# A change to a kernel

A Trainium2 kernel in Tile for eight cores. Each change is traced through the code before it is run; then its result is given, and at the end why.

## The inputs

From the reference program:

~~~python
D_MODEL = 1024
BATCH = 1
SEQ = 1024
DEPTH = 1
HEAD_DIM = 64
N_HEADS_A = 8
N_HEADS_B = 8
N_KV_B = 2
GQA_GROUP = N_HEADS_B // N_KV_B
D_A = N_HEADS_A * HEAD_DIM
D_B = N_HEADS_B * HEAD_DIM
D_KV_B = N_KV_B * HEAD_DIM
D_MIX = D_A + D_B
SPLITS = (D_A, 2 * D_A, 3 * D_A, 4 * D_A, 4 * D_A + D_B, 4 * D_A + D_B + D_KV_B, 4 * D_A + D_B + 2 * D_KV_B)
D_IN = 4 * D_A + 2 * D_B + 2 * D_KV_B
DIL_PATTERNS = ((128, 1), (512, 4), (2048, 16))
BLOCK = 128
GRID_W = 64
ROPE_THETA = 10000.0
N_BUCKETS = 32
MAX_DISTANCE = 1024
PLE_DIM = 256
EPS = 1e-6
NEG_INF = -1e30
kernel_name = "hybrid_dilated_gqa2drope_encoder_layer"
_drawn_inputs = setup_float32
def setup_float32(seed: int = 0) -> dict:
    key = jax.random.key(0)
    ks = jax.random.split(key, 13)
    f32 = jnp.float32
    x = jax.random.normal(ks[0], (BATCH, SEQ, D_MODEL), f32)
    p = jax.random.normal(ks[1], (DEPTH, BATCH, SEQ, PLE_DIM), f32)
    ln_g = 1.0 + 0.02 * jax.random.normal(ks[2], (DEPTH, D_MODEL), f32)
    w_in = jax.random.normal(ks[3], (DEPTH, D_MODEL, D_IN), f32) * D_MODEL ** -0.5
    qn_a = 1.0 + 0.02 * jax.random.normal(ks[4], (DEPTH, HEAD_DIM), f32)
    kn_a = 1.0 + 0.02 * jax.random.normal(ks[5], (DEPTH, HEAD_DIM), f32)
    qn_b = 1.0 + 0.02 * jax.random.normal(ks[6], (DEPTH, HEAD_DIM), f32)
    kn_b = 1.0 + 0.02 * jax.random.normal(ks[7], (DEPTH, HEAD_DIM), f32)
    w_out = jax.random.normal(ks[8], (DEPTH, D_MIX, D_MODEL), f32) * D_MIX ** -0.5
    w_ple = jax.random.normal(ks[9], (DEPTH, PLE_DIM, D_MODEL), f32) * PLE_DIM ** -0.5
    w_pgate = jax.random.normal(ks[10], (DEPTH, D_MODEL, D_MODEL), f32) * D_MODEL ** -0.5
    rel_bias = 0.5 * jax.random.normal(ks[11], (N_BUCKETS, N_HEADS_A), f32)
    return {"x": x, "p": p, "ln_g": ln_g, "w_in": w_in, "qn_a": qn_a, "kn_a": kn_a,
            "qn_b": qn_b, "kn_b": kn_b, "w_out": w_out, "w_ple": w_ple,
            "w_pgate": w_pgate, "rel_bias": rel_bias}
def setup_float32(seed=0):
    import zlib
    import numpy as np
    out = dict(_drawn_inputs(seed))
    spreads = {}
    factors = {'ln_g': 8.0,
     'qn_a': 8.0,
     'kn_a': 8.0,
     'qn_b': 8.0,
     'kn_b': 8.0,
     'rel_bias': 2.916,
     'p': 3.567,
     'w_ple': 3.582,
     'w_pgate': 5.101}
    for name, (base, spread) in spreads.items():
        noise = np.random.default_rng([zlib.crc32(name.encode()), seed]).standard_normal(out[name].shape)
        drawn = base * np.exp(spread * noise) if base else spread * noise
        out[name] = __import__('jax').numpy.asarray(drawn.astype(out[name].dtype))
    for name, factor in factors.items():
        out[name] = (out[name] * factor).astype(out[name].dtype)
    return out
def setup_inputs():
    return {k: jnp.asarray(v).astype(jnp.bfloat16) for k, v in setup_float32(0).items()}
~~~

## The kernel

This version passes the check below. Lines that stand in the diff are not repeated here, as marked.

~~~python
import math
import numpy as np
from concourse import mybir, bass
from concourse.kernels.custom_comms.mesh import tile_mesh_alltoall_device, tile_mesh_allgather_device
# ... lines 5 to 21 stand in the diff
    large = 8 + (np.log(nf / np.float32(8)) / np.float32(math.log(1024 / 8)) * np.float32(8)).astype(np.int32)
# ... lines 23 to 50 stand in the diff
    eye = np.eye(128, dtype=np.float32)
# ... lines 52 to 316 stand in the diff
~~~

## The check

Each version is built for the chip and then run in the instruction-level simulator with its race detector on. The run must end, and the outputs must be finite and agree with the reference within bounds. A version can fail by a data race, a semaphore race, a deadlock, NaN or inf, wrong values, a read of memory that it has not written, or a refusal by the build. The simulator fills memory that was never written with NaN and refuses most reads of bytes that still belong to an earlier tile. Tile gives a tile its slot at its first write; tiles of one tag take their slots in the order in which the code first writes them, while other ready work may be reordered; a deadlock over slots is found when the kernel is built.

## Change 1, to the kernel above

~~~diff
--- before.py
+++ after.py
@@ -5,17 +5,16 @@
 F = mybir.ActivationFunctionType
 A = mybir.AluOpType
 X = mybir.AxisListType
+ET = mybir.EngineType
 BF = mybir.dt.bfloat16
 FH = mybir.dt.float16
 F32 = mybir.dt.float32
 CORES = ("core_a", "core_b", "hbm")
 EPS = 1e-6
 MASK = -60000.0
+GROUPS = [list(range(8))]
 def input_shard_spec():
-    return {
-        "rel_bias": (None, CORES),
-        "p": (None, None, CORES, None),
-    }
+    return {"rel_bias": (None, CORES)}
 def _bucket(rel):
     n = np.abs(rel)
     nf = np.maximum(n, 8).astype(np.float32)
@@ -23,28 +22,29 @@
     large = np.minimum(large, 15)
     return np.where(rel > 0, 16, 0) + np.where(n < 8, n, large)
 def _bias_const():
-    d = np.arange(-1023, 1025)
-    c = (np.abs(d) <= 64).astype(int) + ((d % 4 == 0) & (np.abs(d) <= 256)) + ((d % 16 == 0) & (np.abs(d) <= 1023))
-    oh = np.zeros((33, 2048), np.float32)
-    oh[_bucket(d), np.arange(2048)] = 1.0
-    oh[32] = np.where(c > 0, np.log(np.maximum(c, 1)), MASK)
-    both = np.zeros((33, 2, 2048), np.float32)
-    both[:, 0] = oh
-    both[:, 1, :2047] = oh[:, :2047][:, ::-1]
-    return both.reshape(33, 4096).astype(np.float16)
+    o = np.zeros((33, 4, 512), np.float32)
+    i = np.arange(512) - 255
+    for s in range(4):
+        d = i if s < 2 else -i
+        if s % 2 == 0:
+            c = (np.abs(d) <= 64).astype(int)
+        else:
+            c = (np.abs(d) <= 64).astype(int) + (d % 4 == 0)
+            d = 4 * d
+        o[_bucket(d), s, np.arange(512)] = 1.0
+        o[32, s] = np.where(c > 0, np.log(np.maximum(c, 1)), MASK)
+    return o.reshape(33, 2048).astype(np.float16)
 def _rope_const():
     n = 16
     inv = (10000.0 ** (-np.arange(n, dtype=np.float32) / n)).astype(np.float32)
     t = np.arange(1024)
     ang = np.concatenate([(t // 64)[:, None] * inv, (t % 64)[:, None] * inv], -1).astype(np.float32)
-    cos, sin = np.cos(ang), np.sin(ang)
-    C = np.repeat(cos, 2, -1)
-    S = np.stack([-sin, sin], -1).reshape(1024, 64)
-    out = np.stack([C, S], 1)
-    return out.reshape(8, 128, 2, 64).transpose(1, 2, 0, 3).reshape(128, 1024).astype(np.float16)
+    out = np.stack([np.cos(ang), np.sin(ang)], 1)
+    return out.reshape(8, 128, 2, 32).transpose(1, 2, 0, 3).reshape(128, 512).astype(np.float16)
 def kernel(tc, ins, outs):
     nc = tc.nc
     pid = nc.sync.partition_id()
+    pidv = nc.vector.partition_id()
     x = ins["x"][0]
     w = ins["w_in"][0]
     V, S, G, T = nc.vector, nc.scalar, nc.gpsimd, nc.tensor
@@ -52,265 +52,410 @@
     ident_c = nc.inline_tensor(np.concatenate([eye, eye[::-1]], 1).astype(np.float16), name="ident_c")
     rope_c = nc.inline_tensor(_rope_const(), name="rope_c")
     bias_c = nc.inline_tensor(_bias_const(), name="bias_c")
-    bvec_d = nc.dram_tensor("bvec_d", [2, 2048], FH)
+    bvec_d = nc.dram_tensor("bvec_d", [4, 512], FH)
+    v_d = nc.dram_tensor("v_d", [1024, 65], FH)
     with tc.sbuf_pool(name="cst", bufs=1) as cst, tc.sbuf_pool(name="wk", bufs=2) as wk, \
-            tc.psum_pool(name="pA", bufs=3) as pA, tc.psum_pool(name="pS", bufs=2) as pS:
+            tc.psum_pool(name="pA", bufs=3) as pA, tc.psum_pool(name="pS", bufs=2) as pS, \
+            tc.manual_schedule(engines={ET.PE, ET.Activation, ET.DVE, ET.SP}):
+        def big():
+            return pA.tile([128, 1024], F32, name="a")
         idj = cst.tile([128, 256], FH, name="idj")
-        nc.sync.dma_start(out=idj[:], in_=ident_c[:])
         ident, anti = idj[:, 0:128], idj[:, 128:256]
-        identb = cst.tile([128, 128], BF, name="identb")
-        V.tensor_copy(identb[:], ident)
         gl = cst.tile([8, 128], BF, name="gl")
-        nc.scalar.dma_start(out=gl[:], in_=ins["ln_g"][0].rearrange("(k p) -> k p", p=128))
-        xs = [None] * 8
+        xT = cst.tile([128, 2, 8, 512], BF, name="xT")
         wraw = cst.tile([128, 8, 8, 64], BF, name="wraw")
         wv = w.rearrange("(k p) n -> p k n", p=128)
         pidq = pid // 4
-        def load_x(i):
-            xs[i] = cst.tile([128, 1024], BF, name=f"x{i}")
-            nc.sync.dma_start(out=xs[i][:], in_=x[i * 128:(i + 1) * 128, :])
+        wsrc = [pid * 64, pid * 64 + 2048, pid * 64 + 512, pidq * 64 + 2560,
+                pid * 64 + 1024, pid * 64 + 1536, pidq * 64 + 2688, pid * 64 + 2816]
         def load_w(c):
-            for k in (2 * c, 2 * c + 1):
-                nc.sync.dma_start(out=wraw[:, k, 0:4, :],
-                                  in_=wv[:, k, 0:2048].rearrange("p (j c) -> p j c", j=4)[:, :, bass.ds(pid * 64, 64)])
-                nc.sync.dma_start(out=wraw[:, k, 5:7, :],
-                                  in_=wv[:, k, 2560:2816].rearrange("p (j c) -> p j c", j=2)[:, :, bass.ds(pidq * 64, 64)])
-            nc.sync.dma_start(out=wraw[:, 2 * c:2 * c + 2, 4, :], in_=wv[:, 2 * c:2 * c + 2, bass.ds(pid * 64 + 2048, 64)])
-            nc.sync.dma_start(out=wraw[:, 2 * c:2 * c + 2, 7, :], in_=wv[:, 2 * c:2 * c + 2, bass.ds(pid * 64 + 2816, 64)])
-        load_x(0)
-        for c in range(4):
+            ks = slice(4 * c, 4 * c + 4)
+            for j, off in enumerate(wsrc):
+                nc.sync.dma_start(out=wraw[:, ks, j, :], in_=wv[:, ks, bass.ds(off, 64)])
+        def load_x(h, k):
+            nc.sync.dma_start_transpose(out=xT[:, h, k, :], in_=x[h * 512:(h + 1) * 512, k * 128:(k + 1) * 128])
+        nc.sync.dma_start(out=gl[:], in_=ins["ln_g"][0].rearrange("(k p) -> k p", p=128))
+        nc.sync.dma_start(out=idj[:], in_=ident_c[:])
+        for c in range(2):
+            for k in range(4 * c, 4 * c + 4):
+                load_x(0, k)
             load_w(c)
-            load_x(c + 1)
-        for i in range(5, 8):
-            load_x(i)
-        bias_s = cst.tile([33, 4096], FH, name="bias_s")
-        nc.scalar.dma_start(out=bias_s[:], in_=bias_c[:])
-        rb = cst.tile([33, 1], FH, name="rb")
+        for k in range(8):
+            load_x(1, k)
+        rope = cst.tile([128, 2, 8, 32], FH, name="rope")
+        G.dma_start(out=rope[:].rearrange("p a b c -> p (a b c)"), in_=rope_c[:])
+        gbc = cst.tile([128, 2, 64], BF, name="gbc")
+        G.dma_start(out=gbc[:, 0, :], in_=ins["qn_b"][0:1, :].broadcast_to([128, 64]))
+        G.dma_start(out=gbc[:, 1, :], in_=ins["kn_b"][0:1, :].broadcast_to([128, 64]))
+        ga2 = cst.tile([64, 2], BF, name="ga2")
+        G.dma_start(out=ga2[:, 0:1], in_=ins["qn_a"][0:1, :].rearrange("a d -> d a"))
+        G.dma_start(out=ga2[:, 1:2], in_=ins["kn_a"][0:1, :].rearrange("a d -> d a"))
         rbb = cst.tile([32, 1], BF, name="rbb")
-        nc.scalar.dma_start(out=rbb[:], in_=ins["rel_bias"][:, :])
-        G.memset(rb[:], 1.0)
-        V.tensor_copy(rb[0:32, :], rbb[:])
-        rope = cst.tile([128, 2, 8, 64], FH, name="rope")
-        nc.scalar.dma_start(out=rope[:].rearrange("p a b c -> p (a b c)"), in_=rope_c[:])
-        gbc = cst.tile([128, 2, 64], BF, name="gbc")
-        nc.scalar.dma_start(out=gbc[:, 0, :], in_=ins["qn_b"][0:1, :].broadcast_to([128, 64]))
-        nc.scalar.dma_start(out=gbc[:, 1, :], in_=ins["kn_b"][0:1, :].broadcast_to([128, 64]))
-        ga2 = cst.tile([64, 2], BF, name="ga2")
-        nc.scalar.dma_start(out=ga2[:, 0:1], in_=ins["qn_a"][0:1, :].rearrange("a d -> d a"))
-        nc.scalar.dma_start(out=ga2[:, 1:2], in_=ins["kn_a"][0:1, :].rearrange("a d -> d a"))
-        gA = cst.tile([64, 1], F32, name="gA")
-        V.scalar_tensor_tensor(gA[:], ga2[:, 0:1], 0.125, ga2[:, 1:2], A.mult, A.mult)
+        G.dma_start(out=rbb[:], in_=ins["rel_bias"][:, :])
+        bias_s = cst.tile([33, 2048], FH, name="bias_s")
+        G.dma_start(out=bias_s[:], in_=bias_c[:])
+        wz = cst.tile([128, 512], BF, name="wz")
+        V.memset(wz[:], 0.0)
+        warm = big()
+        for i in range(10):
+            T.matmul(warm[:, 0:512], wz[:, 0:128], wz[:], start=True, stop=True)
+        identb = cst.tile([128, 128], BF, name="identb")
+        V.tensor_copy(identb[:], ident)
         lg = cst.tile([128, 8], F32, name="lg")
         lgp = pS.tile([128, 8], BF, name="s")
         T.transpose(lgp[:], gl[:], identb[0:8, 0:8])
         V.tensor_copy(lg[:], lgp[:])
-        wt = cst.tile([128, 8, 512], FH, name="wt")
-        for k in range(8):
-            (V if k % 2 else G).tensor_scalar(wt[:, k, :], wraw[:, k].rearrange("p a b -> p (a b)"), lg[:, k:k + 1], None, A.mult)
         gsc = cst.tile([128, 2, 64], F32, name="gsc")
         G.tensor_scalar(gsc[:, 0, :], gbc[:, 0, :], 0.125, None, A.mult)
         G.tensor_copy(gsc[:, 1, :], gbc[:, 1, :])
         gsw = cst.tile([128, 2, 64], F32, name="gsw")
         gv = gsc[:].rearrange("p a (b c) -> p (a b) c", c=2)
         gw = gsw[:].rearrange("p a (b c) -> p (a b) c", c=2)
-        G.tensor_copy(gw[:, :, 0:1], gv[:, :, 1:2])
+        G.tensor_scalar(gw[:, :, 0:1], gv[:, :, 1:2], -1.0, None, A.mult)
         G.tensor_copy(gw[:, :, 1:2], gv[:, :, 0:1])
         RC = cst.tile([128, 8, 2, 64], FH, name="RC")
         RS = cst.tile([128, 8, 2, 64], FH, name="RS")
         for j in range(2):
-            G.tensor_tensor(RC[:, :, j, :], rope[:, 0], gsc[:, j:j + 1, :].broadcast_to([128, 8, 64]), A.mult)
-            G.tensor_tensor(RS[:, :, j, :], rope[:, 1], gsw[:, j:j + 1, :].broadcast_to([128, 8, 64]), A.mult)
-        brow = cst.tile([1, 4096], FH, name="brow")
-        for j in range(4):
-            bp = pA.tile([128, 1024], F32, name="a")
-            for h in range(2):
-                T.matmul(bp[0:1, h * 512:(h + 1) * 512], rb[:], bias_s[:, j * 1024 + h * 512:j * 1024 + (h + 1) * 512], start=True, stop=True)
-            S.copy(brow[:, j * 1024:(j + 1) * 1024], bp[0:1, :])
-        nc.scalar.dma_start(out=bvec_d[:].rearrange("a b -> (a b)").unsqueeze(0), in_=brow[:])
-        strips = []
-        for a in range(2):
-            st = cst.tile([128, 1920], FH, name=f"strip{a}")
-            src = bvec_d[a:a + 1, 0:1920]
-            src = bass.AP(src.tensor, src.offset, [[1, 128], [1, 1920]])
-            nc.scalar.dma_start(out=st[:], in_=src)
-            strips.append(st)
+            for c in range(2):
+                for dst, tb, gg in ((RC, 0, gsc), (RS, 1, gsw)):
+                    d = dst[:, :, j, :].rearrange("p t (d c) -> p t d c", c=2)[:, :, :, c]
+                    g1 = gg[:, j:j + 1, :].rearrange("p o (d c) -> p o d c", c=2)[:, :, :, c]
+                    G.tensor_tensor(d, rope[:, tb], g1.broadcast_to([128, 8, 32]), A.mult)
         qA = cst.tile([128, 1024], FH, name="qA")
         kA = cst.tile([128, 1024], FH, name="kA")
         qB = cst.tile([128, 1024], FH, name="qB")
         kB = cst.tile([128, 1024], FH, name="kB")
+        vg = cst.tile([128, 8, 2, 130], FH, name="vg")
         for t in (qA, kA):
             G.memset(t[64:128, :], 0.0)
         for t in (qB, kB):
             G.memset(t[0:64, :], 0.0)
         G.memset(kA[64:65, :], 1.0)
         G.memset(kB[0:1, :], 1.0)
-        vg = cst.tile([128, 8, 2, 130], FH, name="vg")
-        G.memset(vg[:], 1.0)
-        nh = cst.tile([128, 8], F32, name="nh")
-        G.memset(nh[:], -0.5)
-        ssx = cst.tile([128, 8], F32, name="ssx")
+        G.memset(vg[:, :, :, 64:65], 1.0)
+        wt = cst.tile([128, 8, 512], FH, name="wt")
+        sqx = cst.tile([128, 2, 8, 512], BF, name="sqx")
+        ones = cst.tile([128, 1], BF, name="ones")
+        V.memset(ones[:], 1.0)
         msx = cst.tile([128, 8], F32, name="msx")
-        rx = cst.tile([128, 8], F32, name="rx")
         epx = cst.tile([128, 8], F32, name="epx")
-        rq = cst.tile([128, 8, 4], F32, name="rq")
+        rt = cst.tile([128, 4, 10], F32, name="rt")
         ssq = cst.tile([128, 8, 4], F32, name="ssq")
-        xT = cst.tile([128, 8, 8, 128], BF, name="xT")
-        qk = cst.tile([128, 8, 2, 2, 64], FH, name="qk")
-        for t in range(4):
-            pj = pA.tile([128, 2, 512], F32, name="a")
+        qk = cst.tile([128, 8, 4, 64], FH, name="qk")
+        pj = [None] * 4
+        def proj(t, k):
             for u in range(2):
                 i = 2 * t + u
-                junk = wk.tile([128, 1024], FH, name="junk")
-                S.activation(junk[:], xs[i][:], F.Square, accum_out=ssx[:, i:i + 1])
-                xp = pS.tile([128, 8, 128], BF, name="s")
+                T.matmul(pj[t][:, u * 512:(u + 1) * 512], xT[:, i // 4, k, (i % 4) * 128:(i % 4) * 128 + 128], wt[:, k, :],
+                         start=(k == 0), stop=(k == 7))
+        def rowstat(h):
+            mp = pS.tile([128, 4], F32, name="s")
+            for i in range(4):
                 for k in range(8):
-                    T.transpose(xp[:, k, :], xs[i][:, k * 128:(k + 1) * 128], identb[:])
-                V.tensor_copy(xT[:, i], xp[:])
-                for k in range(8):
-                    T.matmul(pj[:, u, :], xT[:, i, k, :], wt[:, k, :], start=(k == 0), stop=(k == 7))
+                    T.matmul(mp[:, i:i + 1], sqx[:, h, k, i * 128:(i + 1) * 128], ones[:], start=(k == 0), stop=(k == 7))
+            hs = slice(4 * h, 4 * h + 4)
+            V.tensor_scalar(msx[:, hs], mp[:], 1.0 / 1024, EPS, A.mult, A.add)
+            V.tensor_scalar(epx[:, hs], msx[:, hs], EPS, None, A.mult)
+        def s1(t):
+            sq = wk.tile([128, 2, 256], F32, name="sq")
+            S.activation(sq[:], pj[t][:].rearrange("p (u c) -> p u c", u=2)[:, :, 0:256], F.Square)
+            return sq
+        def s2(t, sq):
             sl = slice(2 * t, 2 * t + 2)
-            G.tensor_scalar(msx[:, sl], ssx[:, sl], 1.0 / 1024, EPS, A.mult, A.add)
-            G.tensor_tensor(rx[:, sl], msx[:, sl], nh[:, 0:2], A.pow)
-            G.tensor_scalar(epx[:, sl], msx[:, sl], EPS, None, A.mult)
-            pv = pj[:].rearrange("p u (b c) -> p u b c", b=2)
-            sq = wk.tile([128, 2, 2, 128], F32, name="sq")
-            for u in range(2):
-                S.activation(sq[:, u], pv[:, u, :, 0:128], F.Square)
-            V.tensor_reduce(ssq[:, sl, :], sq[:].rearrange("p u b (j d) -> p u (b j) d", d=64), X.X, A.add)
+            V.tensor_reduce(ssq[:, sl, :], sq[:].rearrange("p u (h d) -> p u h d", d=64), X.X, A.add)
+            V.scalar_tensor_tensor(rt[:, t, 0:8].rearrange("p (u h) -> p u h", u=2), ssq[:, sl, :], 1.0 / 64,
+                                   epx[:, sl].unsqueeze(2).broadcast_to([128, 2, 4]), A.mult, A.add)
+            V.tensor_copy(rt[:, t, 8:10], msx[:, sl])
+            S.activation(rt[:, t, :], rt[:, t, :], F.Sqrt)
+            V.reciprocal(rt[:, t, :], rt[:, t, :])
+        def s3(t):
+            sl = slice(2 * t, 2 * t + 2)
+            V.tensor_tensor(qk[:, sl].rearrange("p u h d -> p u (h d)").rearrange("p u (h d) -> p u h d", d=64),
+                            pj[t][:].rearrange("p (u c) -> p u c", u=2)[:, :, 0:256].rearrange("p u (h d) -> p u h d", d=64),
+                            rt[:, t, 0:8].rearrange("p (u h) -> p u h", u=2).unsqueeze(3).broadcast_to([128, 2, 4, 64]), A.mult)
             for u in range(2):
                 i = 2 * t + u
-                G.tensor_scalar(rq[:, i, :], ssq[:, i, :], 1.0 / 64, epx[:, i:i + 1], A.mult, A.add)
-            G.tensor_tensor(rq[:, sl, :], rq[:, sl, :], nh[:].rearrange('p (a b) -> p a b', a=2), A.pow)
+                S.activation(vg[:, i].rearrange("p b (j d) -> p (b j) d", d=65)[:, :, 0:64],
+                             pj[t][:, u * 512 + 256:(u + 1) * 512].rearrange("p (b d) -> p b d", d=64), F.Copy,
+                             scale=rt[:, t, 8 + u:9 + u])
+            qb = qk[:, sl].rearrange("p u (j b) d -> p u j b d", b=2)[:, :, :, 1, :]
+            t1 = wk.tile([128, 2, 2, 64], FH, name="t1")
+            t2 = wk.tile([128, 2, 2, 64], FH, name="t2")
+            V.tensor_tensor(t1[:], qb, RC[:, sl], A.mult)
             for u in range(2):
                 i = 2 * t + u
-                for b in range(2):
-                    V.tensor_tensor(qk[:, i, :, b, :], pv[:, u, b, 0:128].rearrange("p (j d) -> p j d", j=2),
-                                    rq[:, i, 2 * b:2 * b + 2].unsqueeze(2).broadcast_to([128, 2, 64]), A.mult)
-                S.activation(vg[:, i].rearrange("p b (j d) -> p b j d", d=65)[:, :, :, 0:64],
-                             pv[:, u, :, 128:256].rearrange("p b (j d) -> p b j d", d=64), F.Copy, scale=rx[:, i:i + 1])
-                qb = qk[:, i, :, 1, :]
-                t1 = wk.tile([128, 2, 64], FH, name="t1")
-                t2 = wk.tile([128, 2, 64], FH, name="t2")
-                V.tensor_tensor(t1[:], qb, RC[:, i], A.mult)
-                qs = qb.rearrange("p j (d c) -> p j d c", c=2)
-                t2v = t2[:].rearrange("p j (d c) -> p j d c", c=2)
+                qs = qk[:, i].rearrange("p (j b) (d c) -> p j b d c", b=2, c=2)[:, :, 1]
+                t2v = t2[:, u].rearrange("p j (d c) -> p j d c", c=2)
                 rsv = RS[:, i].rearrange("p j (d c) -> p j d c", c=2)
                 for c in range(2):
                     V.tensor_tensor(t2v[:, :, :, c], qs[:, :, :, 1 - c], rsv[:, :, :, c], A.mult)
-                V.tensor_tensor(qb, t1[:], t2[:], A.add)
+            V.tensor_tensor(qb, t1[:], t2[:], A.add)
+        def s4(t):
             for j, (dA, dB) in enumerate(((qA, qB), (kA, kB))):
                 tp = pS.tile([128, 256], FH, name="s")
                 for u in range(2):
-                    T.transpose(tp[:, u * 128:(u + 1) * 128], qk[:, 2 * t + u, j].rearrange("p b d -> p (b d)"), ident)
+                    T.transpose(tp[:, u * 128:(u + 1) * 128], qk[:, 2 * t + u, 2 * j:2 * j + 2].rearrange("p b d -> p (b d)"), ident)
                 cs = slice(t * 256, (t + 1) * 256)
                 if j == 0:
                     V.tensor_scalar(dA[0:64, cs], tp[0:64, :], gA[:], None, A.mult)
                 else:
                     V.tensor_copy(dA[0:64, cs], tp[0:64, :])
                 S.copy(dB[64:128, cs], tp[64:128, :])
+        pj[0] = big()
+        pj[1] = big()
+        for k in range(8):
+            V.tensor_scalar(wt[:, k, :], wraw[:, k].rearrange("p a b -> p (a b)"), lg[:, k:k + 1], None, A.mult)
+            S.activation(sqx[:, 0, k, :], xT[:, 0, k, :], F.Square)
+            proj(0, k)
+            proj(1, k)
+        gA = cst.tile([64, 1], F32, name="gA")
+        V.scalar_tensor_tensor(gA[:], ga2[:, 0:1], 0.125, ga2[:, 1:2], A.mult, A.mult)
+        rb = cst.tile([33, 1], FH, name="rb")
+        V.memset(rb[:], 1.0)
+        V.tensor_copy(rb[0:32, :], rbb[:])
+        rowstat(0)
+        sq0 = s1(0)
+        sq1 = s1(1)
+        pj[2] = big()
+        for k in range(8):
+            proj(2, k)
+        s2(0, sq0)
+        s3(0)
+        s2(1, sq1)
+        for k in range(8):
+            S.activation(sqx[:, 1, k, :], xT[:, 1, k, :], F.Square)
+        s3(1)
+        pj[3] = big()
+        for k in range(8):
+            proj(3, k)
+        rowstat(1)
+        s4(0)
+        s4(1)
+        sq2 = s1(2)
+        s2(2, sq2)
+        s3(2)
+        sq3 = s1(3)
+        s2(3, sq3)
+        s3(3)
+        brow = cst.tile([1, 2048], FH, name="brow")
+        for j in range(2):
+            bp = big()
+            for h in range(2):
+                T.matmul(bp[0:1, h * 512:(h + 1) * 512], rb[:], bias_s[:, j * 1024 + h * 512:j * 1024 + (h + 1) * 512], start=True, stop=True)
+            S.copy(brow[:, j * 1024:(j + 1) * 1024], bp[0:1, :])
+        nc.sync.dma_start(out=bvec_d[:].rearrange("a b -> (a b)").unsqueeze(0), in_=brow[:])
+        strips = cst.tile([128, 4, 384], FH, name="strips")
+        bsrc = bvec_d[0:1, 0:384]
+        nc.sync.dma_start(out=strips[:], in_=bass.AP(bsrc.tensor, bsrc.offset, [[1, 128], [512, 4], [1, 384]]))
+        s4(2)
+        s4(3)
+        nc.sync.dma_start(out=v_d[:].rearrange("(i p) c -> p i c", p=128), in_=vg[:, :, 0, 0:65])
+        vcl = cst.tile([128, 2, 4, 65], FH, name="vcl")
+        nc.sync.dma_start(out=vcl[:].rearrange("p g r c -> p g (r c)"), in_=v_d[:].rearrange("(g p r) c -> p g (r c)", g=2, r=4))
         wo = cst.tile([128, 8, 1024], BF, name="wo")
         nc.sync.dma_start(out=wo[0:64], in_=ins["w_out"][0, 0:512].rearrange("(k p) n -> p k n", p=64))
         nc.sync.dma_start(out=wo[64:128], in_=ins["w_out"][0, 512:1024].rearrange("(k p) n -> p k n", p=64))
-        wg = cst.tile([128, 8, 1024], BF, name="wg")
-        nc.sync.dma_start(out=wg[:], in_=ins["w_pgate"][0].rearrange("(k p) n -> p k n", p=128))
         wp = cst.tile([128, 2, 1024], BF, name="wp")
         nc.sync.dma_start(out=wp[:], in_=ins["w_ple"][0].rearrange("(k p) n -> p k n", p=128))
         pr = cst.tile([128, 256], BF, name="pr")
-        nc.sync.dma_start(out=pr[:], in_=ins["p"][0, 0])
-        xm = cst.tile([128, 1024], BF, name="xm")
-        nc.sync.dma_start(out=xm[:], in_=x[bass.ds(pid * 128, 128), :])
+        for h in range(2):
+            nc.sync.dma_start(out=pr[h * 64:(h + 1) * 64, :], in_=ins["p"][0, 0, bass.ds(pid * 64 + h * 512, 64), :])
+        wg = cst.tile([128, 8, 1024], BF, name="wg")
+        nc.sync.dma_start(out=wg[:], in_=ins["w_pgate"][0].rearrange("(k p) n -> p k n", p=128))
         sg = cst.tile([128, 8, 2, 64], FH, name="sg")
-        gview = vg[:, :, :, 65:129]
-        S.activation(sg[:], gview, F.Tanh, scale=0.5)
-        V.scalar_tensor_tensor(sg[:].rearrange("p a b c -> p (a b) c"), sg[:].rearrange("p a b c -> p (a b) c"), 1.0,
-                               gview.rearrange("p a b c -> p (a b) c"), A.add, A.mult)
-        mcol = cst.tile([128, 2, 8], FH, name="mcol")
+        mA = cst.tile([128, 2, 8], FH, name="mA")
+        mB = cst.tile([128, 8], FH, name="mB")
+        m23 = cst.tile([1, 1024], F32, name="m23")
         y = cst.tile([128, 8, 2, 64], BF, name="y")
         yT = cst.tile([128, 8, 128], BF, name="yT")
-        rden = cst.tile([128, 16], F32, name="rden")
-        for qh in range(2):
+        rden = cst.tile([128, 2, 8], F32, name="rden")
+        PA = cst.tile([128, 2, 8, 256], FH, name="PA")
+        accs = cst.tile([65, 1024], BF, name="accs")
+        def window(i):
+            return min(max(128 * i - 64, 0), 768)
+        def units(pat, g):
+            out = []
+            for n in range(4):
+                i = 4 * g + n
+                if pat == 0:
+                    s = window(i)
+                    out.append((slice(128 * i, 128 * i + 128), slice(s, s + 256), s - 128 * i + 128))
+                else:
+                    r, h = i // 2, i % 2
+                    out.append((slice(r + 512 * h, r + 512 * h + 509, 4), slice(r, r + 1021, 4), 128 - 128 * h))
+            return out
+        def band(pat, g, rev, lhs, rhs, kk):
+            sp = big()
+            us = units(pat, g)
             for b in range(2):
-                q_, k_ = ((qA, kA), (qB, kB))[b]
-                lo = 64 * b
-                for ii in range(4):
-                    i = qh * 4 + ii
-                    sp = pA.tile([128, 1024], F32, name="a")
-                    for h in range(2):
-                        o = sp[:, h * 512:(h + 1) * 512]
-                        T.matmul(o, q_[lo:lo + 64, i * 128:(i + 1) * 128], k_[lo:lo + 64, h * 512:(h + 1) * 512], start=True, stop=(b == 1))
-                        if b == 0:
-                            x0 = 896 - 128 * i + 512 * h
-                            T.matmul(o, anti, strips[0][:, x0:x0 + 512], start=False, stop=True)
-                    V.tensor_reduce(mcol[:, b, i:i + 1], sp[:], X.X, A.max)
-                mp = pS.tile([1, 512], F32, name="s")
-                for ii in range(4):
-                    i = qh * 4 + ii
-                    T.matmul(mp[:, ii * 128:(ii + 1) * 128], mcol[:, b, i:i + 1], ident, start=True, stop=True)
-                arow = 64 * (1 - b)
-                V.tensor_scalar(q_[arow:arow + 1, qh * 512:(qh + 1) * 512], mp[:], -1.0, None, A.mult)
-                P = wk.tile([128, 8, 512], FH, name="P")
-                for jj in range(4):
-                    sp = pA.tile([128, 1024], F32, name="a")
-                    for h in range(2):
-                        j = 2 * jj + h
-                        o = sp[:, h * 512:(h + 1) * 512]
-                        T.matmul(o, k_[:, j * 128:(j + 1) * 128], q_[:, qh * 512:(qh + 1) * 512], start=True, stop=(b == 1))
-                        if b == 0:
-                            x0 = 896 - 128 * j + 512 * qh
-                            T.matmul(o, anti, strips[1][:, x0:x0 + 512], start=False, stop=True)
-                    S.activation(P[:, 2 * jj:2 * jj + 2, :].rearrange("p a b -> p (a b)"), sp[:], F.Exp)
-                po = pS.tile([128, 4, 65], F32, name="s")
-                for ii in range(4):
-                    for j in range(8):
-                        T.matmul(po[:, ii, :], P[:, j, ii * 128:(ii + 1) * 128], vg[:, j, b, 0:65], start=(j == 0), stop=(j == 7))
-                for ii in range(4):
-                    i = qh * 4 + ii
-                    r = rden[:, b * 8 + i:b * 8 + i + 1]
-                    V.tensor_scalar(r, po[:, ii, 64:65], 2.0, None, A.mult)
-                    V.reciprocal(r, r)
-                    V.scalar_tensor_tensor(y[:, i, b, :], po[:, ii, 0:64], r, sg[:, i, b, :], A.mult, A.mult)
+                x0, x1 = us[2 * b][2], us[2 * b + 1][2]
+                st = strips[:, 2 * rev + pat, x0:x0 + 256]
+                st = bass.AP(st.tensor, st.offset, [list(st.ap[0]), [x1 - x0, 2], [1, 256]])
+                T.matmul(sp[:, b * 512:(b + 1) * 512], anti, st, start=True, stop=False, skip_group_check=True)
+                for n in (2 * b, 2 * b + 1):
+                    T.matmul(sp[:, n * 256:(n + 1) * 256], lhs[0:kk, us[n][0]], rhs[0:kk, us[n][1]], start=False,
+                             stop=(n % 2 == 1), skip_group_check=True)
+            return sp
+        def a_p1(pat, g):
+            sp = band(pat, g, 0, qA, kA, 64)
+            V.tensor_reduce(mA[:, pat, 4 * g:4 * g + 4], sp[:].rearrange("p (a b) -> p a b", a=4), X.X, A.max)
+        def a_p2(pat, g):
+            sp = band(pat, g, 1, kA, qA, 128)
+            S.activation(PA[:, pat, 4 * g:4 * g + 4, :].rearrange("p a b -> p (a b)"), sp[:], F.Exp)
+        def m_row(dst, cols):
+            for n in range(cols.shape[1]):
+                T.matmul(dst[:, n * 128:(n + 1) * 128], cols[:, n:n + 1], ident, start=True, stop=True)
+        def b_p1(i):
+            sp = big()
+            for h in range(2):
+                T.matmul(sp[:, h * 512:(h + 1) * 512], qB[64:128, i * 128:(i + 1) * 128], kB[64:128, h * 512:(h + 1) * 512], start=True, stop=True)
+            V.tensor_reduce(mB[:, i:i + 1], sp[:], X.X, A.max)
+        def b_row(h):
+            mp = pS.tile([1, 512], F32, name="s")
+            m_row(mp, mB[:, 4 * h:4 * h + 4])
+            S.mul(qB[0:1, h * 512:(h + 1) * 512], mp[:], -1.0)
+        def b_p2(h, P, jj):
+            sp = big()
+            for u in range(2):
+                j = 2 * jj + u
+                T.matmul(sp[:, u * 512:(u + 1) * 512], kB[:, j * 128:(j + 1) * 128], qB[:, h * 512:(h + 1) * 512], start=True, stop=True)
+            S.activation(P[:, 2 * jj:2 * jj + 2, :].rearrange("p a b -> p (a b)"), sp[:], F.Exp)
+        def finish(b, h, po):
+            r4 = rden[:, b, 4 * h:4 * h + 4]
+            V.tensor_scalar(r4, po[:, :, 64:65].rearrange("p a b -> p (a b)"), 2.0, None, A.mult)
+            V.reciprocal(r4, r4)
+            for n in range(4):
+                i = 4 * h + n
+                V.scalar_tensor_tensor(y[:, i, b, :], po[:, n, 0:64], rden[:, b, i:i + 1], sg[:, i, b, :], A.mult, A.mult)
+        def b_pv(h, P):
+            po = pS.tile([128, 4, 65], F32, name="s")
+            for n in range(4):
+                for j in range(8):
+                    T.matmul(po[:, n, :], P[:, j, n * 128:(n + 1) * 128], vg[:, j, 1, 0:65], start=(j == 0), stop=(j == 7))
+            finish(1, h, po)
+        def a_pv():
+            acc = big()
+            started = set()
+            def mm(c0, c1, step, lhsT, rhs):
+                bank = c0 // 512
+                T.matmul(acc[0:65, c0:c1:step], lhsT, rhs, start=(bank not in started), stop=True, skip_group_check=True)
+                started.add(bank)
+            for i in range(8):
+                r, g = i // 2, i % 2
+                for b in range(2):
+                    mm(512 * b + r, 512 * b + r + 509, 4, vcl[:, g, r, :], PA[:, 1, i, b * 128:(b + 1) * 128])
+            for j in range(8):
+                s = window(j)
+                cuts = [s] + [c for c in (512,) if s < c < s + 256] + [s + 256]
+                for c0, c1 in zip(cuts, cuts[1:]):
+                    mm(c0, c1, 1, vg[:, j, 0, 0:65], PA[:, 0, j, c0 - s:c1 - s])
+            V.tensor_copy(accs[:, 0:512], acc[0:65, 0:512])
+            S.copy(accs[:, 512:1024], acc[0:65, 512:1024])
+        def a_fin(h):
+            po = pS.tile([128, 4, 66], BF, name="s")
+            for n in range(4):
+                i = 4 * h + n
+                T.transpose(po[:, n, 0:65], accs[:, i * 128:(i + 1) * 128], identb[0:65, 0:65])
+            finish(0, h, po)
+        def y_t(h):
             yp = pS.tile([128, 4, 128], BF, name="s")
-            for ii in range(4):
-                i = qh * 4 + ii
-                T.transpose(yp[:, ii, :], y[:, i].rearrange("p a b -> p (a b)"), identb[:])
-            V.tensor_copy(yT[:, qh * 4:qh * 4 + 4, :], yp[:])
-        yr = cst.tile([128, 8, 128], BF, name="yr")
-        tile_mesh_alltoall_device(tc, yr[:], yT[:], replica_groups=[list(range(8))])
+            for n in range(4):
+                T.transpose(yp[:, n, :], y[:, 4 * h + n].rearrange("p a b -> p (a b)"), identb[:])
+            V.tensor_copy(yT[:, 4 * h:4 * h + 4, :], yp[:])
+        yr = [cst.tile([128, 8, 64], BF, name=f"yr{h}") for h in range(2)]
+        og = [cst.tile([64, 8, 1024], BF, name=f"og{h}") for h in range(2)]
+        for h in range(2):
+            V.tensor_copy(yr[h][:, 0, 0:4], rt[:, 3, 0:4])
+            V.tensor_copy(og[h][:, 0, 0:4], rt[0:64, 3, 0:4])
+        a_p1(1, 0)
+        a_p1(1, 1)
+        a_p1(0, 0)
+        gview = vg[:, :, :, 65:129].rearrange("p a b c -> p (a b) c")
+        sgv = sg[:].rearrange("p a b c -> p (a b) c")
+        S.activation(sgv, gview, F.Tanh, scale=0.5)
+        a_p1(0, 1)
+        mp23 = big()
+        m_row(mp23[0:1, :], mA[:, 1, :])
+        S.mul(m23[:].rearrange("a (p r) -> a r p", r=4), mp23[0:1, :].rearrange("a (r p) -> a r p", r=4), -1.0)
+        b_p1(0)
+        mp1 = big()
+        m_row(mp1[0:1, :], mA[:, 0, :])
+        V.scalar_tensor_tensor(qA[64:65, :], mp1[0:1, :], -1.0, m23[:], A.mult, A.min)
+        b_p1(1)
+        a_p2(1, 0)
+        a_p2(1, 1)
+        b_p1(2)
+        a_p2(0, 0)
+        b_p1(3)
+        a_p2(0, 1)
+        b_row(0)
+        V.scalar_tensor_tensor(sgv, sgv, 1.0, gview, A.add, A.mult)
+        PB = [wk.tile([128, 8, 512], FH, name="PB") for _ in range(2)]
+        b_p1(4)
+        b_p2(0, PB[0], 0)
+        a_pv()
+        b_p2(0, PB[0], 1)
+        b_p1(5)
+        a_fin(0)
+        b_p2(0, PB[0], 2)
+        b_p1(6)
+        b_p2(0, PB[0], 3)
+        a_fin(1)
+        b_p1(7)
+        b_pv(0, PB[0])
+        y_t(0)
+        b_row(1)
+        for jj in range(4):
+            b_p2(1, PB[1], jj)
         pT = cst.tile([128, 2, 128], BF, name="pT")
         pp = pS.tile([128, 2, 128], BF, name="s")
         for k in range(2):
             T.transpose(pp[:, k, :], pr[:, k * 128:(k + 1) * 128], identb[:])
         V.tensor_copy(pT[:], pp[:])
-        ple = cst.tile([128, 1024], F32, name="ple")
-        pl = pA.tile([128, 1024], F32, name="a")
-        for h in range(2):
+        ple = cst.tile([128, 8, 128], F32, name="ple")
+        pl = big()
+        for m in range(8):
             for k in range(2):
-                T.matmul(pl[:, h * 512:(h + 1) * 512], pT[:, k, :], wp[:, k, h * 512:(h + 1) * 512], start=(k == 0), stop=(k == 1))
-        S.mul(ple[:], pl[:], 0.5)
-        x1 = cst.tile([128, 1024], F32, name="x1")
-        x1b = cst.tile([128, 1024], BF, name="x1b")
-        xo = pA.tile([128, 1024], F32, name="a")
-        for h in range(2):
-            hs = slice(h * 512, (h + 1) * 512)
-            for k in range(8):
-                T.matmul(xo[:, hs], yr[:, k, :], wo[:, k, hs], start=(k == 0), stop=(k == 7))
-            V.tensor_tensor(x1b[:, hs], xo[:, hs], xm[:, hs], A.add)
-            V.tensor_tensor(x1[:, hs], xo[:, hs], xm[:, hs], A.add)
-        x1T = cst.tile([128, 8, 128], BF, name="x1T")
-        xp = pS.tile([128, 8, 128], BF, name="s")
-        for k in range(8):
-            T.transpose(xp[:, k, :], x1b[:, k * 128:(k + 1) * 128], identb[:])
-        V.tensor_copy(x1T[:], xp[:])
-        gp = pA.tile([128, 1024], F32, name="a")
-        og = cst.tile([128, 8, 1024], BF, name="og")
-        o = cst.tile([128, 1024], BF, name="o")
-        th = cst.tile([128, 1024], F32, name="th")
-        for h in range(2):
-            hs = slice(h * 512, (h + 1) * 512)
-            for k in range(8):
-                T.matmul(gp[:, hs], x1T[:, k, :], wg[:, k, hs], start=(k == 0), stop=(k == 7))
-            S.activation(th[:, hs], gp[:, hs], F.Tanh, scale=0.5)
-            V.scalar_tensor_tensor(th[:, hs], th[:, hs], 1.0, ple[:, hs], A.add, A.mult)
-            V.tensor_tensor(o[:, hs], th[:, hs], x1[:, hs], A.add)
-        tile_mesh_allgather_device(tc, og[:], o[:], "R p f -> S p R f", replica_groups=[list(range(8))])
-        nc.sync.dma_start(out=outs[0][0].rearrange("(r p) f -> p r f", p=128), in_=og[:])
+                T.matmul(pl[:, m * 128:(m + 1) * 128], wp[:, k, m * 128:(m + 1) * 128], pT[:, k, :], start=(k == 0), stop=(k == 1))
+        V.tensor_scalar(ple[:].rearrange("p a b -> p (a b)"), pl[:], 0.5, None, A.mult)
+        def a2a(h):
+            tile_mesh_alltoall_device(tc, yr[h][:], yT[:, 4 * h:4 * h + 4, :].rearrange("p a b -> p (a b)").rearrange("p (s f) -> p s f", s=8),
+                                      replica_groups=GROUPS)
+        def x1(h):
+            xo = pS.tile([128, 8, 64], F32, name="s")
+            for m in range(8):
+                for r in range(8):
+                    T.matmul(xo[:, m, :], wo[:, r, m * 128:(m + 1) * 128], yr[h][:, r, :], start=(r == 0), stop=(r == 7))
+            x1b = wk.tile([128, 8, 64], BF, name="x1b")
+            V.tensor_tensor(x1b[:], xo[:], xT[:, h, :, bass.ds(pidv * 64, 64)], A.add)
+            return x1b
+        def gate(h, x1b):
+            gp = pS.tile([128, 8, 64], F32, name="s")
+            for m in range(8):
+                for k in range(8):
+                    T.matmul(gp[:, m, :], wg[:, k, m * 128:(m + 1) * 128], x1b[:, k, :], start=(k == 0), stop=(k == 7))
+            th = wk.tile([128, 8, 64], F32, name="th")
+            S.activation(th[:], gp[:], F.Tanh, scale=0.5)
+            o = wk.tile([128, 8, 64], BF, name="o")
+            V.scalar_tensor_tensor(o[:], th[:], 1.0, ple[:, :, h * 64:(h + 1) * 64], A.add, A.mult)
+            return o
+        def final(h, x1b, o):
+            op = big()
+            for m in range(8):
+                T.matmul(op[0:64, m * 128:(m + 1) * 128], x1b[:, m, :], identb[:], start=True, stop=False)
+                T.matmul(op[0:64, m * 128:(m + 1) * 128], o[:, m, :], identb[:], start=False, stop=True)
+            ob = wk.tile([64, 1024], BF, name="ob")
+            S.copy(ob[:, 0:512], op[0:64, 0:512])
+            V.tensor_copy(ob[:, 512:1024], op[0:64, 512:1024])
+            tile_mesh_allgather_device(tc, og[h][:], ob[:], "R p f -> S p R f", replica_groups=GROUPS)
+            nc.sync.dma_start(out=outs[0][0, h * 512:(h + 1) * 512].rearrange("(r p) f -> p r f", p=64), in_=og[h][:])
+        a2a(0)
+        xb0 = x1(0)
+        b_pv(1, PB[1])
+        y_t(1)
+        a2a(1)
+        o0 = gate(0, xb0)
+        final(0, xb0, o0)
+        xb1 = x1(1)
+        o1 = gate(1, xb1)
+        final(1, xb1, o1)
~~~

### Trace

1. Hunks in order.
- Header: adds `ET` and `GROUPS`; `p` loses its shard entry, so each core takes its rows by `pid`.
- Constants: the bias table becomes [33, 2048], four strips of 512; the rope table becomes [128, 512].
- Setup: adds `pidv`; `bvec_d` becomes [4, 512]; `v_d` is new; `manual_schedule` covers PE, Activation, DVE and SP.
- Loads: `xT` arrives by DMA transpose, so `x0..x7` and `xm` go; small loads move to GpSimd.
- Projection: `proj`, `rowstat` and `s1..s4` use `pj[0..3]` in tag "a" and small tiles in tag "s".
- Attention: banded A with `PA`, `vcl`, `accs`; B with two `PB` tiles.
- Tail: two token halves, each with its alltoall, gate, `final` and allgather; `yr` and `og` are two tiles each.

2. Bias indices. The strip source `[[1, 128], [512, 4], [1, 384]]` ends at 127 + 1536 + 383 = 2046, inside 2048. With `anti`, column c of query q gets entry 127 - q + x0 + c, and subtracting 255 gives x0 + c - q - 128. For pat 0, i = 0 has s = 0 and x0 = 128; i = 3 has s = 320 and x0 = 64; i = 7 has s = 768 and x0 = 0. Each gives key minus query. For pat 1, x0 = 128 - 128h gives the same distance in units of four. The reversed strips use `-i`, which suits keys on partitions. The largest slice end is 384, the strip width. The two-block steps are -64, 0 or -128, and every resulting address stays inside the strip.

3. Does splitting the patterns keep the counts? Pat 0 holds |d| <= 64. Pat 1 holds |4d| <= 256 and multiples of 16. Their exponentials add in `acc`, which equals the old summed count. The maximum joins both through `A.min` of the negated rows. `m23` is reordered from (r p) to (p r), so entry 4p + r holds query r + 4p. The indices agree.

4. Accumulation bits. In `band`, the `anti` matmul starts over 512 columns of one bank, and two matmuls without start add into halves of it. In `a_pv`, the first trip (i = 0, b = 0) starts bank 0 and b = 1 starts bank 1. Later strided writes find clear bits and overwrite, or set bits and add. The Trainium skill's PSUM page allows one start per bank and quadrant set, and every output has M = 65, so the quadrants match. `proj` keeps one group per bank, and `rowstat` runs its four groups one after another.

5. Does the 65-column bf16 transpose damage a neighbour? By the PSUM page, an odd count zeroes the following half-word. `po` has stride 66, so column 65 takes that zero and is never read. Each run starts on a 4-byte boundary.

6. Slots under manual order. Tag "a" has three slots of two banks: `warm`, `pj[0]`, `pj[1]`; `pj[2]` reuses `warm`'s, and `pj[3]` waits for the readers of `pj[0]`. Those are `s1(0)` and `s3(0)`, which need `rowstat(0)`, placed on PE before `proj(2)`. No cycle forms. At `rowstat(1)`, the second-half squares precede the `s3(1)` activations on ScalarE and wait only for `xT`. Later, `acc` is drained by VectorE and ScalarE copies before `a_fin(0)`. Tag "s" has two one-bank slots; `xo` releases after `x1b`. PSUM totals 3*2 + 2 = 8 banks, exactly full.

7. New names and first writers. `vg` column 64 is set by GpSimd, columns 0:64 and 65:129 by `s3`; column 129 stays unwritten and unread. `v_d` is written from `vg[:, :, 0, 0:65]` before `vcl` reads it. Index (g p r) is token 512g + 4p + r, matching keys `r + 512 * h + 4p`. `wsrc` offsets 0, 2048, 512, 2560, 1024, 1536, 2688 and 2816 match the splits. `x1` adds `xT[:, h, :, bass.ds(pidv * 64, 64)]`, whose rows match the alltoall split into eight blocks of 64. Its other input is PSUM, so the quadrant rule for two SBUF inputs is not met. The bodies of the mesh functions are not printed.

8. Space: does SBUF still hold everything? Bytes per partition in `cst`, running totals:
- `idj` 512, `gl` 256, `xT` 16384, `wraw` 8192, `rope` 1024, `gbc` 256: 26624.
- `bias_s` 4096, `wz` 1024, `identb` 256, `gsc` and `gsw` 1024, `RC` and `RS` 4096: 37120.
- `qA`, `kA`, `qB`, `kB` 8192, `vg` 4160, `wt` 8192, `sqx` 16384, `qk` 4096: 78144.
- `brow` 4096, `strips` 3072, `vcl` 1040, `wo` 16384, `wp` 4096, `pr` 512, `wg` 16384: 123728.
- `sg` 2048, `m23` 4096, `y` 2048, `yT` 2048, `PA` 8192, `accs` 2048: 144208.
- `yr0` and `yr1` 2048, `og0` and `og1` 32768, `pT` 512, `ple` 4096: 183632.
- Small tiles such as `rt`, `ssq` and `lg`: about 510 unpadded, so 184142.

9. `wk` has two slots per tag: `sq` 2048, `t1` 512, `t2` 512, `PB` 8192, `x1b` 1024, `th` 2048, `o` 1024, `ob` 2048. That is 17408, doubled 34816. The total is 218958. The SBUF page of the Trainium skill gives 224 KiB less 16 KiB of DMA scratch, about 212992 bytes. The excess is 5966 bytes, before padding.

10. Does the same count reject the passing code? Its `cst` comes to about 181 KB (`x0..x7` 16384, one `og` 16384), and `wk` is 2 * (2048 + 2048 + 256 + 256 + 8192) = 25600. The sum is near 206.7 KB, under the limit, so the count agrees with it. The growth comes from the second `og` (16384), `sqx`, `PA` and the new `wk` tags. Partial-partition tiles save nothing: `og` with 64 rows and `m23` with one row keep their bytes on all partitions. Could dead `wraw` or `sqx` lend their bytes? Without `offset=`, slots are shared only among tiles of one tag, and these names are all distinct within one open pool.

11. Weighing. Indices, accumulation, slots and first writes close. The SBUF total exceeds the usable bytes by nearly 6 KB, which would be met at allocation, before any instruction runs. The doubt is whether the allocator packs distinct tags by lifetime or leaves the scratch out. The forecast is a refusal by the build for lack of space.

Verdict before the run: the build refuses it (chance of passing: 39 in 100).

### Result

The version was refused by the build.

~~~text
ValueError: Not enough space for pool "wk" with 34 kb per partition, max_allocated=0 in MemoryType.SB. There was 27.84375 kb per partition left
Pool allocated at kernel.py:72
~~~

## Why change 1 failed

Another version passed the same check. Against the failing version:

~~~diff
--- before.py
+++ after.py
@@ -134,7 +134,7 @@
         G.memset(kB[0:1, :], 1.0)
         G.memset(vg[:, :, :, 64:65], 1.0)
         wt = cst.tile([128, 8, 512], FH, name="wt")
-        sqx = cst.tile([128, 2, 8, 512], BF, name="sqx")
+        sqx = cst.tile([128, 8, 512], BF, name="sqx")
         ones = cst.tile([128, 1], BF, name="ones")
         V.memset(ones[:], 1.0)
         msx = cst.tile([128, 8], F32, name="msx")
@@ -152,7 +152,7 @@
             mp = pS.tile([128, 4], F32, name="s")
             for i in range(4):
                 for k in range(8):
-                    T.matmul(mp[:, i:i + 1], sqx[:, h, k, i * 128:(i + 1) * 128], ones[:], start=(k == 0), stop=(k == 7))
+                    T.matmul(mp[:, i:i + 1], sqx[:, k, i * 128:(i + 1) * 128], ones[:], start=(k == 0), stop=(k == 7))
             hs = slice(4 * h, 4 * h + 4)
             V.tensor_scalar(msx[:, hs], mp[:], 1.0 / 1024, EPS, A.mult, A.add)
             V.tensor_scalar(epx[:, hs], msx[:, hs], EPS, None, A.mult)
@@ -205,7 +205,7 @@
         pj[1] = big()
         for k in range(8):
             V.tensor_scalar(wt[:, k, :], wraw[:, k].rearrange("p a b -> p (a b)"), lg[:, k:k + 1], None, A.mult)
-            S.activation(sqx[:, 0, k, :], xT[:, 0, k, :], F.Square)
+            S.activation(sqx[:, k, :], xT[:, 0, k, :], F.Square)
             proj(0, k)
             proj(1, k)
         gA = cst.tile([64, 1], F32, name="gA")
@@ -223,7 +223,7 @@
         s3(0)
         s2(1, sq1)
         for k in range(8):
-            S.activation(sqx[:, 1, k, :], xT[:, 1, k, :], F.Square)
+            S.activation(sqx[:, k, :], xT[:, 1, k, :], F.Square)
         s3(1)
         pj[3] = big()
         for k in range(8):
~~~

The two SBUF pools together ask for more bytes per partition than the allocator can give them. In `wk`, with `bufs=2`, the tags `sq` 2048, `t1` 512, `t2` 512, `PB` 8192, `x1b` 1024, `th` 2048, `o` 1024 and `ob` 2048 sum to 17408; doubled this is 34816, the message's 34 kb. The message leaves 27.84375 kb, 28512 bytes, so 6304 are missing.

The rest is held by `cst`: 184142 bytes unpadded, among them `sqx` and `xT` at 16384 each, two `og` tiles at 32768 and `PA` at 8192. The SBUF page's 208 KiB (212992) less 28512 gives 184480, which is 338 more; padding each tile to 32 bytes would explain 178 of that, and the printed text does not show the rest. Every named `cst` tile keeps its own slot, by the language's tag rule.

The repair makes `sqx` `[128, 8, 512]`, freeing 8192 bytes: 36704 is then left for 34816. The other three edits drop the half index, so the second squares reuse the bytes after `rowstat(0)` has read them, an order Tile's dependency tracking keeps. This cures the shortage. The rule, that pools must fit in a partition, comes from the message; the limit's size comes from the skill page.

On a chip. The build refuses this version, so no program exists and nothing reaches a chip.

The trace in hindsight. The forecast was right. Steps 8 and 9 decided it: 183632 plus 510 is 184142, plus 34816 is 218958, which is 5966 over 212992; each running total recounts. The message's 6304 is larger by 338, and the trace had marked its own sum "before padding". One clause of step 6 is false, though the forecast did not rest on it: `s1(0)` only squares `pj[0]` and does not need `rowstat(0)`; only `s3(0)` does, through `epx` and `rt`. The result settles step 11's doubt, since distinct `cst` tags were not packed by lifetime and the scratch was evidently left out of the space. Step 7 noted that the mesh bodies are not printed, and nothing rested on them.

To carry over. When a rewrite adds or doubles large single-buffer tiles and new tags in a two-slot pool, add every tag in bytes against the 208 KiB usable per partition; a dead tile under its own name still holds its space.
